# Restructuring of the TensorE routine that computes the first two output tiles of the gate/up and QKV phases

A Trainium2 kernel in raw Bass, reviewed for correctness before it was run.

## The reference

~~~python
import math
import jax, jax.numpy as jnp
from jax import lax
import numpy as np
import jax
import jax.numpy as jnp
D_MODEL = 1024
BATCH = 1
SEQ = 256
DEPTH = 2
HEAD_DIM = 64
N_Q_HEADS = 8
N_KV_HEADS = 2
GQA_GROUP = N_Q_HEADS // N_KV_HEADS
ATTN_WIDTH = N_Q_HEADS * HEAD_DIM
KV_WIDTH = N_KV_HEADS * HEAD_DIM
N_CONV_GROUPS = 8
CONV_WIDTH = N_CONV_GROUPS * HEAD_DIM
MIX_WIDTH = ATTN_WIDTH + CONV_WIDTH
CONV_K = 3
WINDOW = 128
BLOCK = 128
D_FF = 2816
NORM_EPS = 1e-6
Q_END = ATTN_WIDTH
K_END = Q_END + KV_WIDTH
V_END = K_END + KV_WIDTH
CB_END = V_END + CONV_WIDTH
CC_END = CB_END + CONV_WIDTH
CH_END = CC_END + CONV_WIDTH
IN_WIDTH = CH_END
def rms_norm(x, gain):
    xf = x.astype(jnp.float32)
    inv = lax.rsqrt(jnp.mean(xf * xf, axis=-1, keepdims=True) + NORM_EPS)
    return (xf * inv).astype(x.dtype) * gain
def swiglu(h, w_gate, w_up, w_down):
    return (jax.nn.silu(h @ w_gate) * (h @ w_up)) @ w_down
def alibi_slopes(n_heads):
    return jnp.exp2(-8.0 * jnp.arange(1, n_heads + 1, dtype=jnp.float32) / n_heads)
def short_conv(b_gate, c_gate, h_conv, conv_w):
    u = c_gate * h_conv
    w = conv_w.astype(u.dtype)[:, None, :]
    y = lax.conv_general_dilated(
        u, w, window_strides=(1,), padding=[(CONV_K - 1, 0)],
        dimension_numbers=("NWC", "WIO", "NWC"), feature_group_count=CONV_WIDTH)
    return b_gate * y
def sliding_window_attention(q, k, v, sink):
    bsz, seq = q.shape[0], q.shape[1]
    nb = seq // BLOCK
    qb = q.reshape(bsz, nb, BLOCK, N_KV_HEADS, GQA_GROUP, HEAD_DIM)
    kb = k.reshape(bsz, nb, BLOCK, N_KV_HEADS, HEAD_DIM)
    vb = v.reshape(bsz, nb, BLOCK, N_KV_HEADS, HEAD_DIM)
    pad = ((0, 0), (1, 0), (0, 0), (0, 0), (0, 0))
    k_band = jnp.concatenate([jnp.pad(kb, pad)[:, :-1], kb], axis=2)
    v_band = jnp.concatenate([jnp.pad(vb, pad)[:, :-1], vb], axis=2)
    scale = 1.0 / math.sqrt(HEAD_DIM)
    scores = jnp.einsum("bnqkgd,bnskd->bnkgqs", qb, k_band).astype(jnp.float32) * scale
    qi = jnp.arange(BLOCK)[:, None]
    kj = jnp.arange(2 * BLOCK)[None, :]
    dist = qi + BLOCK - kj
    in_window = (dist >= 0) & (dist < WINDOW)
    blk = jnp.arange(nb)[:, None, None]
    mask = in_window[None] & ((blk > 0) | (kj[None] >= BLOCK))
    slopes = alibi_slopes(N_Q_HEADS).reshape(N_KV_HEADS, GQA_GROUP)
    bias = -slopes[:, :, None, None] * dist.astype(jnp.float32)[None, None]
    scores = scores + bias[None, None]
    mask_b = mask[None, :, None, None]
    scores = jnp.where(mask_b, scores, -jnp.inf)
    sink_l = sink.astype(jnp.float32).reshape(1, 1, N_KV_HEADS, GQA_GROUP, 1, 1)
    m = jnp.maximum(jnp.max(scores, axis=-1, keepdims=True), sink_l)
    p = jnp.where(mask_b, jnp.exp(scores - m), 0.0)
    denom = jnp.sum(p, axis=-1, keepdims=True) + jnp.exp(sink_l - m)
    probs = (p / denom).astype(v.dtype)
    out = jnp.einsum("bnkgqs,bnskd->bnqkgd", probs, v_band)
    return out.reshape(bsz, seq, ATTN_WIDTH)
def first_inputs(seed: int = 0) -> dict:
    key = jax.random.key(seed)
    ks = jax.random.split(key, 20)
    f32 = jnp.float32
    def w(k, shape, fan_in):
        return jax.random.normal(k, shape, f32) * (fan_in ** -0.5)
    def gain(k, shape):
        return 1.0 + 0.05 * jax.random.normal(k, shape, f32)
    return {
        "x": jax.random.normal(ks[0], (BATCH, SEQ, D_MODEL), f32),
        "ffn1_norm": gain(ks[1], (DEPTH, D_MODEL)),
        "ffn1_wg": w(ks[2], (DEPTH, D_MODEL, D_FF), D_MODEL),
        "ffn1_wu": w(ks[3], (DEPTH, D_MODEL, D_FF), D_MODEL),
        "ffn1_wd": w(ks[4], (DEPTH, D_FF, D_MODEL), D_FF),
        "mix_norm": gain(ks[5], (DEPTH, D_MODEL)),
        "w_in": w(ks[6], (DEPTH, D_MODEL, IN_WIDTH), D_MODEL),
        "conv_w": w(ks[7], (DEPTH, CONV_K, CONV_WIDTH), CONV_K),
        "attn_sink": 0.5 * jax.random.normal(ks[8], (DEPTH, N_Q_HEADS), f32),
        "w_out": w(ks[9], (DEPTH, MIX_WIDTH, D_MODEL), MIX_WIDTH),
        "ffn2_norm": gain(ks[10], (DEPTH, D_MODEL)),
        "ffn2_wg": w(ks[11], (DEPTH, D_MODEL, D_FF), D_MODEL),
        "ffn2_wu": w(ks[12], (DEPTH, D_MODEL, D_FF), D_MODEL),
        "ffn2_wd": w(ks[13], (DEPTH, D_FF, D_MODEL), D_FF),
        "final_norm": gain(ks[14], (D_MODEL,)),
    }
def first_block(x, ffn1_norm, ffn1_wg, ffn1_wu, ffn1_wd, mix_norm, w_in, conv_w,
              attn_sink, w_out, ffn2_norm, ffn2_wg, ffn2_wu, ffn2_wd, final_norm):
    bsz, seq, _ = x.shape
    for l in range(DEPTH):
        x = x + 0.5 * swiglu(rms_norm(x, ffn1_norm[l]), ffn1_wg[l], ffn1_wu[l], ffn1_wd[l])
        h = rms_norm(x, mix_norm[l])
        z = h @ w_in[l]
        q = z[..., :Q_END].reshape(bsz, seq, N_Q_HEADS, HEAD_DIM)
        k = z[..., Q_END:K_END].reshape(bsz, seq, N_KV_HEADS, HEAD_DIM)
        v = z[..., K_END:V_END].reshape(bsz, seq, N_KV_HEADS, HEAD_DIM)
        attn_out = sliding_window_attention(q, k, v, attn_sink[l])
        conv_out = short_conv(z[..., V_END:CB_END], z[..., CB_END:CC_END],
                              z[..., CC_END:CH_END], conv_w[l])
        x = x + jnp.concatenate([attn_out, conv_out], axis=-1) @ w_out[l]
        x = x + 0.5 * swiglu(rms_norm(x, ffn2_norm[l]), ffn2_wg[l], ffn2_wu[l], ffn2_wd[l])
    return rms_norm(x, final_norm)
DEPTH_2 = 1
N_META = 16
GRID_W = 64
EPS = 1e-6
MLA_HEADS = 8
MLA_NOPE = 128
MLA_ROPE = 64
MLA_V = 128
MLA_Q_RANK = 256
MLA_KV_RANK = 256
MLA_WIDTH = MLA_HEADS * MLA_V
ROPE_BASE = 10000.0
Q_BLOCK = 128
NA_HEADS = 16
NA_HEAD_DIM = 64
NA_WIDTH = NA_HEADS * NA_HEAD_DIM
NA_WIN_R = 8
NA_WIN_C = 16
D_INNER = MLA_WIDTH + NA_WIDTH
IN_SIZES = (MLA_Q_RANK, MLA_KV_RANK, MLA_ROPE, MLA_WIDTH, NA_WIDTH, NA_WIDTH, NA_WIDTH, NA_WIDTH)
D_IN_PROJ = sum(IN_SIZES)
def _rmsnorm(x, w):
    xf = x.astype(jnp.float32)
    y = xf * lax.rsqrt(jnp.mean(xf * xf, axis=-1, keepdims=True) + EPS)
    return (y * w.astype(jnp.float32)).astype(x.dtype)
def _rope(x, cos, sin):
    x1, x2 = jnp.split(x.astype(jnp.float32), 2, axis=-1)
    return jnp.concatenate([x1 * cos - x2 * sin, x2 * cos + x1 * sin], axis=-1).astype(x.dtype)
def _mla(q_lat, kv_lat, k_pe, w_uq, w_ukv, q_lat_w, kv_lat_w, qn_w, qpe_w, kn_w, kpe_w):
    B, L, _ = q_lat.shape
    q = (_rmsnorm(q_lat, q_lat_w) @ w_uq).reshape(B, L, MLA_HEADS, MLA_NOPE + MLA_ROPE)
    kv = (_rmsnorm(kv_lat, kv_lat_w) @ w_ukv).reshape(B, L, MLA_HEADS, MLA_NOPE + MLA_V)
    q_nope, q_pe = q[..., :MLA_NOPE], q[..., MLA_NOPE:]
    k_nope, v = kv[..., :MLA_NOPE], kv[..., MLA_NOPE:]
    q_nope = _rmsnorm(q_nope, qn_w)
    k_nope = _rmsnorm(k_nope, kn_w)
    pos = jnp.arange(L, dtype=jnp.float32)
    inv_freq = ROPE_BASE ** (-(jnp.arange(0, MLA_ROPE, 2, dtype=jnp.float32) / MLA_ROPE))
    ang = pos[:, None] * inv_freq[None, :]
    cos, sin = jnp.cos(ang), jnp.sin(ang)
    q_pe = _rope(_rmsnorm(q_pe, qpe_w), cos[None, :, None, :], sin[None, :, None, :])
    k_pe = _rope(_rmsnorm(k_pe, kpe_w), cos[None], sin[None])
    scale = (MLA_NOPE + MLA_ROPE) ** -0.5
    n_blk = -(-L // Q_BLOCK)
    pad = n_blk * Q_BLOCK - L
    qn = jnp.pad(q_nope, ((0, 0), (0, pad), (0, 0), (0, 0)))
    qn = qn.reshape(B, n_blk, Q_BLOCK, MLA_HEADS, MLA_NOPE).transpose(1, 0, 2, 3, 4)
    qp = jnp.pad(q_pe, ((0, 0), (0, pad), (0, 0), (0, 0)))
    qp = qp.reshape(B, n_blk, Q_BLOCK, MLA_HEADS, MLA_ROPE).transpose(1, 0, 2, 3, 4)
    def block(args):
        qn_b, qp_b = args
        s = (jnp.einsum('bqhd,bkhd->bhqk', qn_b, k_nope)
             + jnp.einsum('bqhr,bkr->bhqk', qp_b, k_pe))
        p = jax.nn.softmax(s.astype(jnp.float32) * scale, axis=-1).astype(v.dtype)
        return jnp.einsum('bhqk,bkhd->bqhd', p, v)
    o = lax.map(block, (qn, qp))
    o = o.transpose(1, 0, 2, 3, 4).reshape(B, n_blk * Q_BLOCK, MLA_WIDTH)
    return o[:, :L]
def _na(q, k, v, q_w, k_w, rel_bias, meta_bias):
    B, L, _ = q.shape
    n_real = L - N_META
    rows = n_real // GRID_W
    win_r = min(NA_WIN_R, rows)
    n_win = win_r * NA_WIN_C
    scale = NA_HEAD_DIM ** -0.5
    q = _rmsnorm(q.reshape(B, L, NA_HEADS, NA_HEAD_DIM), q_w)
    k = _rmsnorm(k.reshape(B, L, NA_HEADS, NA_HEAD_DIM), k_w)
    v = v.reshape(B, L, NA_HEADS, NA_HEAD_DIM)
    q_meta, k_meta, v_meta = q[:, :N_META], k[:, :N_META], v[:, :N_META]
    q_grid = q[:, N_META:].reshape(B, rows, GRID_W, NA_HEADS, NA_HEAD_DIM)
    k_grid = k[:, N_META:].reshape(B, rows, GRID_W, NA_HEADS, NA_HEAD_DIM)
    v_grid = v[:, N_META:].reshape(B, rows, GRID_W, NA_HEADS, NA_HEAD_DIM)
    cols = np.arange(GRID_W)
    c0 = np.clip(cols - NA_WIN_C // 2, 0, GRID_W - NA_WIN_C)
    col_idx_np = c0[:, None] + np.arange(NA_WIN_C)[None, :]
    col_idx = jnp.asarray(col_idx_np, dtype=jnp.int32)
    dc_idx = jnp.asarray(col_idx_np - cols[:, None] + (NA_WIN_C - 1), dtype=jnp.int32)
    meta_b = meta_bias.astype(jnp.float32)[None, :, None, :]
    def row_block(args):
        r, q_row = args
        r0 = jnp.clip(r - win_r // 2, 0, rows - win_r)
        k_rows = lax.dynamic_slice_in_dim(k_grid, r0, win_r, axis=1)
        v_rows = lax.dynamic_slice_in_dim(v_grid, r0, win_r, axis=1)
        k_win = k_rows[:, :, col_idx]
        v_win = v_rows[:, :, col_idx]
        dr_idx = r0 + jnp.arange(win_r, dtype=jnp.int32) - r + (NA_WIN_R - 1)
        bias = rel_bias[:, dr_idx[None, :, None], dc_idx[:, None, :]]
        s_win = (jnp.einsum('bqhd,brqchd->bhqrc', q_row, k_win).astype(jnp.float32) * scale
                 + bias.astype(jnp.float32)[None])
        s_meta = jnp.einsum('bqhd,bmhd->bhqm', q_row, k_meta).astype(jnp.float32) * scale + meta_b
        s = jnp.concatenate([s_win.reshape(B, NA_HEADS, GRID_W, n_win), s_meta], axis=-1)
        p = jax.nn.softmax(s, axis=-1).astype(v.dtype)
        p_win = p[..., :n_win].reshape(B, NA_HEADS, GRID_W, win_r, NA_WIN_C)
        p_meta = p[..., n_win:]
        return (jnp.einsum('bhqrc,brqchd->bqhd', p_win, v_win)
                + jnp.einsum('bhqm,bmhd->bqhd', p_meta, v_meta))
    o_grid = lax.map(row_block, (jnp.arange(rows, dtype=jnp.int32), q_grid.transpose(1, 0, 2, 3, 4)))
    o_real = o_grid.transpose(1, 0, 2, 3, 4).reshape(B, n_real, NA_WIDTH)
    s_mm = jnp.einsum('bqhd,bmhd->bhqm', q_meta, k_meta).astype(jnp.float32) * scale + meta_b
    p_mm = jax.nn.softmax(s_mm, axis=-1).astype(v.dtype)
    o_meta = jnp.einsum('bhqm,bmhd->bqhd', p_mm, v_meta).reshape(B, N_META, NA_WIDTH)
    return jnp.concatenate([o_meta, o_real], axis=1)
def second_inputs(seed: int = 0) -> dict:
    key = jax.random.key(seed)
    ks = jax.random.split(key, 20)
    f32 = jnp.float32
    def nrm(k, shape, scale):
        return jax.random.normal(k, shape, f32) * scale
    def gain(k, shape):
        return 1.0 + 0.05 * jax.random.normal(k, shape, f32)
    return {
        "x": jax.random.normal(ks[0], (BATCH, SEQ, D_MODEL), f32),
        "meta_tokens": nrm(ks[1], (N_META, D_MODEL), 1.0),
        "norm_w": gain(ks[2], (DEPTH_2, D_MODEL)),
        "w_in": nrm(ks[3], (DEPTH_2, D_MODEL, D_IN_PROJ), D_MODEL ** -0.5),
        "q_lat_norm_w": gain(ks[4], (DEPTH_2, MLA_Q_RANK)),
        "kv_lat_norm_w": gain(ks[5], (DEPTH_2, MLA_KV_RANK)),
        "w_uq": nrm(ks[6], (DEPTH_2, MLA_Q_RANK, MLA_HEADS * (MLA_NOPE + MLA_ROPE)), MLA_Q_RANK ** -0.5),
        "w_ukv": nrm(ks[7], (DEPTH_2, MLA_KV_RANK, MLA_HEADS * (MLA_NOPE + MLA_V)), MLA_KV_RANK ** -0.5),
        "mla_qn_w": gain(ks[8], (DEPTH_2, MLA_NOPE)),
        "mla_qpe_w": gain(ks[9], (DEPTH_2, MLA_ROPE)),
        "mla_kn_w": gain(ks[10], (DEPTH_2, MLA_NOPE)),
        "mla_kpe_w": gain(ks[11], (DEPTH_2, MLA_ROPE)),
        "na_q_norm_w": gain(ks[12], (DEPTH_2, NA_HEAD_DIM)),
        "na_k_norm_w": gain(ks[13], (DEPTH_2, NA_HEAD_DIM)),
        "na_rel_bias": nrm(ks[14], (DEPTH_2, NA_HEADS, 2 * NA_WIN_R - 1, 2 * NA_WIN_C - 1), 0.5),
        "na_meta_bias": nrm(ks[15], (DEPTH_2, NA_HEADS, N_META), 0.5),
        "w_out": nrm(ks[16], (DEPTH_2, D_INNER, D_MODEL), D_INNER ** -0.5),
    }
def second_block(x, meta_tokens, norm_w, w_in, q_lat_norm_w, kv_lat_norm_w, w_uq, w_ukv,
              mla_qn_w, mla_qpe_w, mla_kn_w, mla_kpe_w, na_q_norm_w, na_k_norm_w,
              na_rel_bias, na_meta_bias, w_out):
    B = x.shape[0]
    meta = jnp.broadcast_to(meta_tokens.astype(x.dtype)[None], (B, N_META, D_MODEL))
    h_res = jnp.concatenate([meta, x], axis=1)
    split_at = [int(s) for s in np.cumsum(IN_SIZES)[:-1]]
    for l in range(DEPTH_2):
        h = _rmsnorm(h_res, norm_w[l])
        proj = h @ w_in[l]
        q_lat, kv_lat, k_pe, g_mla, na_q, na_k, na_v, g_na = jnp.split(proj, split_at, axis=-1)
        y_mla = _mla(q_lat, kv_lat, k_pe, w_uq[l], w_ukv[l], q_lat_norm_w[l], kv_lat_norm_w[l],
                     mla_qn_w[l], mla_qpe_w[l], mla_kn_w[l], mla_kpe_w[l]) * jax.nn.silu(g_mla)
        y_na = _na(na_q, na_k, na_v, na_q_norm_w[l], na_k_norm_w[l],
                   na_rel_bias[l], na_meta_bias[l]) * jax.nn.silu(g_na)
        h_res = h_res + jnp.concatenate([y_mla, y_na], axis=-1) @ w_out[l]
    return h_res[:, N_META:]
def setup_inputs(seed=0):
    out = dict(first_inputs(seed))
    for name, value in second_inputs(seed + 1).items():
        if name != "x":
            out[name + "_2"] = value
    return out
def reference(
    x, ffn1_norm, ffn1_wg, ffn1_wu, ffn1_wd, mix_norm, w_in, conv_w, attn_sink, w_out,
    ffn2_norm, ffn2_wg, ffn2_wu, ffn2_wd, final_norm, meta_tokens_2, norm_w_2, w_in_2,
    q_lat_norm_w_2, kv_lat_norm_w_2, w_uq_2, w_ukv_2, mla_qn_w_2, mla_qpe_w_2, mla_kn_w_2,
    mla_kpe_w_2, na_q_norm_w_2, na_k_norm_w_2, na_rel_bias_2, na_meta_bias_2, w_out_2,
):
    x = first_block(
        x, ffn1_norm, ffn1_wg, ffn1_wu, ffn1_wd, mix_norm, w_in, conv_w, attn_sink, w_out,
        ffn2_norm, ffn2_wg, ffn2_wu, ffn2_wd, final_norm,
    )
    return second_block(
        x, meta_tokens_2, norm_w_2, w_in_2, q_lat_norm_w_2, kv_lat_norm_w_2, w_uq_2, w_ukv_2,
        mla_qn_w_2, mla_qpe_w_2, mla_kn_w_2, mla_kpe_w_2, na_q_norm_w_2, na_k_norm_w_2,
        na_rel_bias_2, na_meta_bias_2, w_out_2,
    )
_drawn_inputs = setup_inputs
def setup_inputs(seed=0):
    import zlib
    import numpy as np
    out = dict(_drawn_inputs(seed))
    spreads = {}
    factors = {'attn_sink': 4.513,
     'norm_w_2': 6.012,
     'q_lat_norm_w_2': 8.0,
     'kv_lat_norm_w_2': 8.0,
     'mla_qn_w_2': 8.0,
     'mla_qpe_w_2': 8.0,
     'mla_kn_w_2': 8.0,
     'mla_kpe_w_2': 8.0,
     'na_q_norm_w_2': 8.0,
     'na_k_norm_w_2': 8.0,
     'na_meta_bias_2': 3.65}
    for name, (base, spread) in spreads.items():
        noise = np.random.default_rng([zlib.crc32(name.encode()), seed]).standard_normal(out[name].shape)
        drawn = base * np.exp(spread * noise) if base else spread * noise
        out[name] = jnp.asarray(drawn.astype(out[name].dtype))
    for name, factor in factors.items():
        out[name] = (out[name] * factor).astype(out[name].dtype)
    return out
~~~

## The kernel before

This version passed the check below.

Parts that the change does not touch are left out, as marked.

~~~python
from contextlib import ExitStack
import numpy as np
import concourse.bass as bass
from concourse import mybir
F32 = mybir.dt.float32
F32R = mybir.dt.float32r
ACT = mybir.ActivationFunctionType
ALU = mybir.AluOpType
AX_X = mybir.AxisListType.X
P = 128
D = 1024
KT = D // P
T = 256
META = 16
TM = T + META
LAYERS = 2
FF = 2816
FT = FF // P
EPS = 1e-6
MASKED = -1e30
HEADS, HD, BLK = 8, 64, 128
QT = HEADS * HD // P
CT = 4
MH, MN, MR = 8, 128, 64
NH = 16
GW, WR, WC = 64, 4, 16
RELR, RELC = 15, 31
SLOTS = 4
PRIME = 1
LEAD = SLOTS - 1
PT8 = 8 * P
HALF = FT // 2
PTD = HALF * P
GU, DN, QKV, CONV, WOUT = 2 * FT, 2 * KT, QT + 2, 3 * CT, KT
# ... lines 35 to 55 left out
PHASES, LAYER_USES = plan_layer()
MLA_PIECES = 2 + 1 + 2 + 2 + 2 + 2 + 1 + 8
NA_PIECES = 24
FILL = 8 + 8
FILL0 = MLA_PIECES + NA_PIECES
SECOND = FILL0 + FILL + 8
# ... lines 62 to 77 left out
MIX_ORDER = [*range(QT, QT + CT - 1), *range(QT), QT + CT - 1]
LAG = 1
NORM_WIDTH = {"kv": 256, "kpe": 64, "ql": 256, "kn": 128, "qn": 128, "qpe": 64, "naq": 64, "nak": 64}
TOKENS = {"kv": TM, "kpe": TM, "ql": T, "kn": TM, "qn": T, "qpe": T, "naq": T, "nak": TM, "gate": T}
G_NORM = 0
G_CONV = G_NORM + 8 * KT
G_SINK = G_CONV + LAYERS * CT * 3
G_HEAD = G_SINK + LAYERS * HEADS
HEAD_GAIN = {"kv": 0, "ql": 2, "kn": 4, "qn": 5, "kpe": 6, "qpe": 7, "naq": 8, "nak": 9}
SMALL = G_HEAD + 10
def build(nc, xT, metaT, w8, wd, small, mats, btab, rope, colmask, metabias, relbias, out):
    with ExitStack() as ctx:
        def sem(name):
            return ctx.enter_context(nc.semaphore(name))
        def sb(name, shape, dt=F32, stack=ctx):
            return stack.enter_context(nc.sbuf_tensor(name, shape, dt))
# ... lines 94 to 97 left out
        hhi = sb("h_hi", [P, KT * TM + P - META], F32R)
        hlo = sb("h_lo", [P, KT * TM + P - META], F32R)
        sq = sb("squares", [P, 2, TM])
        h32 = sb("h_32", [P, 4, TM])
# ... lines 102 to 106 left out
        S = sb("scores_sb", [P, 2, 3 * BLK])
        Pr = sb("probs", [P, 2, 3 * BLK])
        PT = sb("probs_T", [P, 2, 3 * BLK])
# ... lines 110 to 136 left out
        with ExitStack() as second:
# ... lines 138 to 142 left out
            V = sb("v_heads", [P, 3, D], F32, second)
# ... lines 144 to 148 left out
        bank = [ctx.enter_context(nc.psum_tensor(f"bank{i}", [P, 512], F32)) for i in range(8)]
        SCORE, TRANS, OUT, SUM = 4, (5, 7), (6, 1), 7
        raw_full = [sem(f"raw_full{s}") for s in range(SLOTS)]
        hi_ready = [sem(f"hi_ready{s}") for s in range(SLOTS)]
        lo_ready = [sem(f"lo_ready{s}") for s in range(SLOTS)]
        w_used = [sem(f"w_used{s}") for s in range(SLOTS)]
        x_loaded = [sem(f"x_loaded{p}") for p in range(2)]
        g_loaded = sem("g_loaded")
# ... lines 157 to 161 left out
        ln_done, rstd_done = sem("ln_done"), sem("rstd_done")
        h32_done, h_hi, h_lo = sem("h32_done"), sem("h_hi_done"), sem("h_lo_done")
        x_ready = [sem(f"x_ready{p}") for p in range(2)]
        gate_scaled = [sem(f"gate_scaled{p}") for p in range(2)]
# ... lines 166 to 199 left out
        def wait_output(eng, outs, n):
            piece = outs[n][2]
            if ends_piece(outs, n):
                eng.wait_ge(w_used[piece % SLOTS], uses2(piece))
            else:
                eng.wait_ge(pj_done, mid_outputs(outs, n))
        C_LOADS = 16 * 5
# ... lines 207 to 299 left out
        def _(act):
# ... lines 301 to 303 left out
            def split(slot, cols, count):
                act.wait_ge(raw_full[slot], count * 16)
                act.wait_ge(w_used[slot], count - 1)
                act.activation(whi[:, slot, 0:cols], raw[:, slot, 0:cols], ACT.Copy).then_inc(hi_ready[slot], 1)
            def split_ahead(name, nxt, l, i, j=0, last=True):
                ph, t = PHASES[name], i + LEAD
                if last and t >= ph.pieces:
# ... lines 311 to 332 left out
            def gate_up(name, nxt, l, w):
# ... lines 334 to 348 left out
                with act.Fori(0, GU // SLOTS - 1) as j:
                    lap(j, False)
                lap(0, True)
            def down(name, nxt, l, q):
                act.preload_act_table_set("natural_log_exp_and_others")
# ... lines 354 to 364 left out
                with act.Fori(0, DN // SLOTS - 1) as j:
                    lap(j, False)
                lap(0, True)
            def qkv(l):
                for i in range(LEAD):
# ... lines 370 to 501 left out
            def attention(v0, units, scale, from_psum):
                for i in range(units + 2):
# ... lines 504 to 516 left out
                    if not from_psum and i % 2 and m < 8:
                        act.wait_ge(w_used[(FILL0 + m) % SLOTS], uses2(FILL0 + m))
                        gate_tanh(8 + m, bank[6 + m % 2][:, 0:T])
            projections(MLA, ST_MLA)
            act.preload_act_table_set("exp_and_others")
            attention(0, 2 * MH, MLA_SCALE, True)
            act.preload_act_table_set("natural_log_exp_and_others")
            projections(NA, ST_NA)
            act.preload_act_table_set("exp_and_others")
            attention(2 * MH, 2 * NH, 1.0, False)
            for i in range(8):
                y_high(8 + i)
# ... lines 529 to 531 left out
        def _(dve):
            for s in (*lo_ready, *gate_scaled, *up_scaled, *g_mul, *x_ready, s_add, o_done, cc_done, u_done, m_done):
                dve.sem_inc(s, PRIME)
            def split(slot, cols, count):
                dve.wait_ge(hi_ready[slot], count)
                dve.tensor_tensor(wlo[:, slot, 0:cols], raw[:, slot, 0:cols],
                                  whi[:, slot, 0:cols].bitcast(F32), ALU.subtract).then_inc(lo_ready[slot], 1)
            def split_ahead(name, nxt, l, i, j=0, last=True):
                ph, t = PHASES[name], i + LEAD
                if last and t >= ph.pieces:
# ... lines 542 to 548 left out
            def low(q, k, slot):
                dve.wait_ge(h_hi, q * KT + k + 1)
                h = bass.ds(k * TM, T)
                dve.tensor_tensor(hlo[:, h], h32[:, slot, 0:T], hhi[:, h].bitcast(F32), ALU.subtract)\
                   .then_inc(h_lo, 1)
            def norm(q, n=T):
                dve.wait_ge(rstd_done, q + 1)
                for k in range(KT + 1):
# ... lines 557 to 560 left out
                    if k > 0:
                        dve.wait_ge(h_hi, q * KT + k)
                        c = (k - 1) * TM
                        dve.tensor_tensor(hlo[:, c:c + n], h32[:, (k - 1) % 4, 0:n], hhi[:, c:c + n].bitcast(F32),
                                          ALU.subtract).then_inc(h_lo, 1)
            def gate_up(name, nxt, l, w, q):
                n11 = l * (2 * HALF) + w * HALF
                def lap(j, last):
                    for r in range(SLOTS):
                        i = r if not last else GU - SLOTS + r
                        p = r // 2
                        count = n11 + j + 1 + (HALF - 1 if last else 0)
                        dve.wait_ge(w_used[r], uses(name, i, l, j))
                        if r % 2 == 0:
                            if p == 0:
# ... lines 576 to 590 left out
                with dve.Fori(0, GU // SLOTS - 1) as j:
                    lap(j, False)
                lap(0, True)
            def down(name, nxt, l, q):
                def lap(j, last):
                    for r in range(SLOTS):
                        i = r if not last else DN - SLOTS + r
                        split_ahead(name, nxt, l, i, j, last)
                        if r % 2:
                            p, o2 = r // 2, j if not last else KT // 2 - 1
                            dve.wait_ge(w_used[r], uses(name, i, l, j))
                            xo = x[:, o2 * 2 + p, 0:T]
                            dve.scalar_tensor_tensor(out=xo, in0=bank[4 + p][:, 0:T], scalar=0.5, in1=xo,
# ... lines 604 to 607 left out
                with dve.Fori(0, DN // SLOTS - 1) as j:
                    lap(j, False)
                lap(0, True)
            def qkv(l):
                rstd = rs[:, 0, 0:T]
                dst = [q32[:, j, :] for j in range(QT)] + [k32[:], m32[:, 0, :]]
                dve.wait_ge(rstd_done, l * 3 + 2)
                for i in range(QKV):
                    dve.wait_ge(w_used[PHASES["qkv"].slot(i)], uses("qkv", i, l))
                    dve.tensor_tensor(dst[i], bank[i % 4][:, 0:T], rstd, ALU.mult).then_inc(qkv_done, 1)
                    if i < LEAD:
# ... lines 619 to 658 left out
            def gated(l, jj):
                i = 3 * jj + 2
                dve.wait_ge(w_used[PHASES["conv"].slot(i)], uses("conv", i, l))
                dve.wait_ge(y_step, (l * CT + jj) * 6 + (6 + PRIME))
                dve.tensor_tensor(m32[:, jj % 2], bank[0][:, 0:T], ya[:], ALU.mult).then_inc(m_done, 1)
            def conv(l):
                dve.wait_ge(b_loaded, 16)
                dve.wait_ge(const_set, 2)
                for i in range(CONV):
# ... lines 668 to 673 left out
                    if 0 <= i - 1 < HEADS:
                        denominators(l * HEADS + i - 1, 2 * (i - 1), 2 * i, True)
                    if 0 <= i - 3 < HEADS:
                        out_first(l, i - 3)
# ... lines 678 to 682 left out
                    if kind == 0:
                        dve.wait_ge(w_used[slot], count)
                        dve.wait_ge(rs2_done, l + 1)
                        dve.wait_ge(u_done, c + PRIME)
                        dve.tensor_tensor(cc32[:], bank[2][:, 0:T], rs[:, 1, 0:T], ALU.mult).then_inc(cc_done, 1)
                    if kind == 1:
                        dve.wait_ge(w_used[slot], count)
                        dve.wait_ge(cc_done, c + (1 + PRIME))
                        dve.wait_ge(y_step, c * 6 + PRIME)
# ... lines 692 to 696 left out
            def wout(l, q):
                for o in range(KT):
                    dve.wait_ge(w_used[PHASES["wout"].slot(o)], uses("wout", o, l))
                    xo = x[:, o, 0:T]
                    dve.tensor_tensor(xo, bank[2 + o % 2][:, 0:T], xo, ALU.add).then_inc(x_ready[o % 2], 1)
# ... lines 702 to 757 left out
            def projections(outs, st):
                for n in range(len(outs) + LAG + 3):
# ... lines 760 to 775 left out
                    if g is not None and outs[st["groups"][g][0]][0] in latw:
                        for i in st["groups"][g]:
# ... lines 778 to 781 left out
                            dve.tensor_tensor(ylo[:, off + k * wid:off + (k + 1) * wid], h32[:, c, 0:wid],
                                              yhi[:, off + k * wid:off + (k + 1) * wid].bitcast(F32), ALU.subtract)\
                               .then_inc(h_lo, 1)
                    g = st["done_at"].get(n - LAG)
                    if g is not None:
# ... lines 787 to 789 left out
                            c = st["latent"].get(i, st["ropes"].get(i))
                            if i in st["ropes"] and c >= 2:
                                dve.wait_ge(rope_done, c - 1)
                            gain = G_HEAD + HEAD_GAIN[kind] + (k if kind in latw else 0)
                            nt = TOKENS[kind]
                            ins = dve.scalar_tensor_tensor(
                                out=normed_dst(kind, k, c), in0=bank[i % 4][:, 0:nt], scalar=sml[:, gain:gain + 1],
                                in1=rs[:, g % 2, 0:nt], op0=ALU.mult, op1=ALU.mult)
                            ins.then_inc(pj_taken, 1)
                    i = n - LAG
                    if 0 <= i < len(outs):
                        kind, k, _ = outs[i]
                        if kind in ("uv", "nav"):
                            c, tt = divmod(k, 3)
                            np_ = P if tt < 2 else META
                            wait_output(dve, outs, i)
                            dve.tensor_copy(V[0:np_, tt, c * 512:(c + 1) * 512], bank[out_bank(outs, i)][0:np_, :])\
                               .then_inc(pj_taken, 1)
                        if kind == "gate":
                            wait_output(dve, outs, i)
                            dve.tensor_copy(sgate[:, k], bank[i % 4][:, 0:T]).then_inc(pj_taken, 1)
                    if outs is NA and 0 <= n - 3 < 8:
                        y_low(n - 3)
                    if outs is NA and 0 <= n - 1 < 8:
                        y_product(n - 1, bank[4 + (n - 1) % 2])
                    for piece in pieces[1:]:
                        split2(piece + LEAD)
            def out_second(v, width, dst):
                dve.wait_ge(pv_done, LAYERS * HEADS + v + 1)
                dve.wait_ge(rec_done, LAYERS * HEADS + v + 1)
                dve.tensor_scalar(dst, bank[4 + v % 2][:, 0:width], rec[:, v % 32:v % 32 + 1], None, ALU.mult)\
                   .then_inc(o_done, 1)
            def attention(v0, units, width, mla):
                for i in range(units + 3):
                    m = i // 2
                    if i < units:
                        v = v0 + i
                        h, t = i // 2, i % 2
                        c = v % 32
                        dve.wait_ge(sc_done, LAYERS * HEADS + v + 1)
                        if mla:
                            dve.reduce_max(mx[:, c:c + 1], bank[v % 2][:, 0:TM], AX_X).then_inc(mx_done, 1)
                        else:
                            if t == 0:
                                dve.wait_ge(rel_ready, h + 1)
                            if i >= 2:
                                dve.wait_ge(exp_done, LAYERS * HEADS + v - 1)
                            dve.scalar_tensor_tensor(
                                out=S[:, v % 2, 0:T], in0=bank[v % 2][:, 0:T], scalar=HD ** -0.5,
                                in1=rel[:, h % 2, 2 - 2 * t:6 - 2 * t, :].rearrange("p r c -> p (r c)"),
                                op0=ALU.mult, op1=ALU.add).then_inc(s_add, 1)
                            dve.scalar_tensor_tensor(
                                out=S[:, v % 2, T:TM], in0=bank[v % 2][:, T:TM], scalar=HD ** -0.5,
                                in1=metab[:, h, :], op0=ALU.mult, op1=ALU.add).then_inc(s_add, 1)
                            dve.wait_ge(s_add, LAYERS * HEADS + 2 * (i + 1) + PRIME)
                            dve.reduce_max(mx[:, c:c + 1], S[:, v % 2, 0:TM], AX_X).then_inc(mx_done, 1)
                        dve.wait_ge(mx_done, LAYERS * HEADS + v + 1)
                        dve.tensor_scalar(nm[:, c:c + 1], mx[:, c:c + 1], -(MLA_SCALE if mla else 1.0), None,
                                          ALU.mult).then_inc(nm_done, 1)
                    if i >= 1 and i <= units:
                        v = v0 + i - 1
                        denominators(LAYERS * HEADS + v, v % 32, v % 32 + 1, False)
                    if i >= 3:
                        h, t = (i - 3) // 2, (i - 3) % 2
                        out_second(v0 + i - 3, width, O32[:, t, h * width:(h + 1) * width])
                    if mla and i % 2 and m < 8:
                        silu(m, m, sgate[:, m], silu_all)
                    if not mla and i % 2 and m < FILL:
                        split2(FILL0 + m + LEAD)
                    m = i // 2 - 1
                    if not mla and i % 2 == 0 and 0 <= m < FILL:
                        if m < 8:
                            silu(8 + m, m, bank[6 + m % 2][:, 0:T], fill_taken)
                        else:
                            piece, o = FILL0 + m, m - 8
                            dve.wait_ge(w_used[piece % SLOTS], uses2(piece))
                            dve.tensor_tensor(x[:, o, 0:T], bank[6 + m % 2][:, 0:T], x[:, o, 0:T], ALU.add)\
                               .then_inc(fill_taken, 1)
            projections(MLA, ST_MLA)
            attention(0, 2 * MH, P, True)
            projections(NA, ST_NA)
            attention(2 * MH, 2 * NH, HD, False)
            for i in range(10):
                if i < 8:
                    y_product(8 + i, bank[2 + i % 4])
                if i >= 2:
                    y_low(8 + i - 2)
            for o in range(8):
                piece = FILL0 + FILL + o
                split2(piece + LEAD)
                dve.wait_ge(w_used[piece % SLOTS], uses2(piece))
                dve.wait_ge(fill_taken, FILL)
                dve.tensor_tensor(x[:, o, 0:T], bank[(0, 1, 6, 7)[o % 4]][:, 0:T], x[:, o, 0:T], ALU.add)\
                   .then_inc(res_done, 1)
        @block.tensor
        def _(pe):
            for s in w_used:
                pe.sem_inc(s, PRIME)
            def product(o, slot, t, xh, xl, first, last, n=P):
                h, lo = whi[:, slot, t * P:(t + 1) * P], wlo[:, slot, t * P:(t + 1) * P]
                pe.matmul(o, h, xh, start=first, stop=False)
                pe.matmul(o, h, xl, start=False, stop=False)
                return pe.matmul(o, lo, xh, start=False, stop=last)
            def hcols(k, n=T):
                return hhi[:, k * TM:k * TM + n], hlo[:, k * TM:k * TM + n]
            def tile8(o, slot, n=T):
                for k in range(KT):
                    mm = product(o, slot, k, *hcols(k, n), k == 0, k == KT - 1)
                mm.then_inc(w_used[slot], 1)
            def first_pair(ready, q):
                for k in (*range(KT - 1), KT - 1):
                    for o in range(2) if k == KT - 1 else (0,):
                        if k == 0:
                            ready(0)
                        pe.wait_ge(h_lo, q * KT + k + 1)
                        mm = product(bank[o][:, 0:T], o, k, *hcols(k), k == 0, k == KT - 1)
                        if k == KT - 1:
                            mm.then_inc(w_used[o], 1)
                    if k == KT - 2:
                        ready(1)
                        sum_norm(q)
                        for k1 in range(KT - 1):
                            product(bank[1][:, 0:T], 1, k1, *hcols(k1), k1 == 0, False)
            def sum_norm(q, n=T, first=True, steps=KT - 1):
                pe.wait_ge(acc_step, q * 7 + steps)
                pe.matmul(bank[SUM][:, 0:n], ones[:], acc[:, 0:n], start=first, stop=False)
                pe.wait_ge(sq_done[1], q * 4 + 4)
                pe.matmul(bank[SUM][:, 0:n], ones[:], sq[:, 1, 0:n], start=False, stop=True).then_inc(sum_done, 1)
            def sum_squares(p, count, first, last, n, total, lhs):
                pe.wait_ge(sq_done[p], count)
                pe.matmul(bank[total][:, 0:n], lhs, sq[:, p, 0:n], start=first, stop=last)\
                  .then_inc(sq_used[p], 1)
            def gate_up(name, l, w, q):
                n11 = l * (2 * HALF) + w * HALF
                def ready(r, j):
                    pe.wait_ge(lo_ready[r], uses(name, r, l, j))
                    pe.wait_ge((up_scaled if r % 2 else gate_scaled)[r // 2], n11 + (j + PRIME))
                first_pair(lambda r: ready(r, 0), q)
                for r in (2, 3):
                    ready(r, 0)
                    tile8(bank[r][:, 0:T], r)
                with pe.Fori(1, GU // SLOTS) as j:
                    for r in range(SLOTS):
                        ready(r, j)
                        tile8(bank[r][:, 0:T], r)
            def down(name, l, w, q):
                n11 = l * (2 * HALF) + w * HALF
                def lap(j):
                    for r in range(SLOTS):
                        p, half = r // 2, r % 2
                        pe.wait_ge(lo_ready[r], uses(name, r, l, j))
                        if half == 0:
                            pe.wait_ge(x_ready[p], (q * 4 - 4) + (j + PRIME))
                        pe.wait_ge(g_lo[0], n11 + (HALF + 1) // 2 if half == 0 else n11 + HALF)
                        pe.wait_ge(g_lo[1], n11 + HALF // 2 if half == 0 else n11 + HALF)
                        for k in range(HALF):
                            f = half * HALF + k
                            mm = product(bank[4 + p][:, 0:T], r, k, ghi[:, f, :], glo[:, f, :], f == 0, f == FT - 1)
                        mm.then_inc(w_used[r], 1)
                with pe.Fori(0, DN // SLOTS) as j:
                    lap(j)
            def qkv(l, q):
                first_pair(lambda i: pe.wait_ge(lo_ready[PHASES["qkv"].slot(i)], uses("qkv", i, l)), q)
                for i in range(2, QKV):
                    slot = PHASES["qkv"].slot(i)
                    pe.wait_ge(lo_ready[slot], uses("qkv", i, l))
                    if i >= 4:
                        pe.wait_ge(qkv_done, l * QKV + i - 3)
                    tile8(bank[i % 4][:, 0:T], slot)
            def scores_first(l, h):
                n, j, r = l * HEADS + h, h % QT, h // QT * HD
                pe.wait_ge(qkv_done, l * QKV + QKV - 1)
                pe.wait_ge(s_add, n + PRIME)
                pe.matmul(bank[SCORE][:, 0:BLK], q32[r:r + HD, j, 0:BLK], k32[r:r + HD, 0:BLK], start=True, stop=True)
                pe.matmul(bank[SCORE][:, BLK:3 * BLK], q32[r:r + HD, j, BLK:T], k32[r:r + HD, :], start=True,
                          stop=True).then_inc(sc_done, 1)
            def transpose_first(l, h):
                n = l * HEADS + h
                pe.wait_ge(exp_done, n + 1)
                if h >= 2:
                    pe.wait_ge(pt_done, n - 1 + PRIME)
                for b in range(3):
                    tr = pe.transpose(bank[TRANS[h % 2]][:, b * BLK:(b + 1) * BLK], Pr[:, h % 2, b * BLK:(b + 1) * BLK], ident)
                tr.then_inc(tr_done, 1)
            def pv_first(l, h):
                n, c = l * HEADS + h, h // QT * HD
                pe.wait_ge(v_done, l + 1)
                pe.wait_ge(pt_done, n + (1 + PRIME))
                if h >= 2:
                    pe.wait_ge(o_done, n - 1 + PRIME)
                pt, o = PT[:, h % 2], bank[OUT[h % 2]]
                pe.matmul(o[:, 0:HD], pt[:, 0:BLK], v32[:, 0, c:c + HD], start=True, stop=True)
                pe.matmul(o[:, HD:2 * HD], pt[:, BLK:2 * BLK], v32[:, 0, c:c + HD], start=True, stop=False)
                pe.matmul(o[:, HD:2 * HD], pt[:, 2 * BLK:3 * BLK], v32[:, 1, c:c + HD], start=False,
                          stop=True).then_inc(pv_done, 1)
            def conv(l):
                pe.wait_ge(c_loaded, C_LOADS)
                for i in range(CONV):
                    jj, kind = i // 3, i % 3
                    slot = PHASES["conv"].slot(i)
                    if i < HEADS:
                        scores_first(l, i)
                    if i == 1:
                        pe.wait_ge(qkv_done, l * QKV + QKV)
                        for t in range(2):
                            tr = pe.transpose(bank[OUT[0]][:, t * P:(t + 1) * P], m32[:, 0, t * P:(t + 1) * P], ident)
                        tr.then_inc(vt_done, 1)
                    if i == CONV - 1:
                        pe.wait_ge(o_done, (l + 1) * HEADS + PRIME)
                        for j in range(QT):
                            for t in range(2):
                                tr = pe.transpose(bank[4 + j][:, t * P:(t + 1) * P],
                                                  O32[:, t, j * P:(j + 1) * P], ident)
                            tr.then_inc(ot_done, 1)
                    pe.wait_ge(lo_ready[slot], uses("conv", i, l))
                    if i == 0:
                        pe.wait_ge(qkv_done, l * QKV + QKV - 1)
                    pe.wait_ge([cc_done, u_done, m_done][kind], l * CT + (jj + PRIME))
                    tile8(bank[(2, 3, 0)[kind]][:, 0:T], slot)
                    if 0 <= i - 1 < HEADS:
                        transpose_first(l, i - 1)
                    if 0 <= i - 2 < HEADS:
                        pv_first(l, i - 2)
            def wout(l, q):
                for i in range(2):
                    slot = PHASES["wout"].slot(i)
                    pe.wait_ge(lo_ready[slot], uses("wout", i, l))
                pe.wait_ge(u_done, (l + 1) * CT + PRIME)
                s0, s1 = PHASES["wout"].slot(0), PHASES["wout"].slot(1)
                for n, k in enumerate(MIX_ORDER):
                    pe.wait_ge(mix_lo, l * 8 + n + 1)
                    a = product(bank[2][:, 0:T], s0, k, ghi[:, k, :], glo[:, k, :], n == 0, n == KT - 1)
                    b = product(bank[3][:, 0:T], s1, k, ghi[:, k, :], glo[:, k, :], n == 0, n == KT - 1)
                a.then_inc(w_used[s0], 1)
                b.then_inc(w_used[s1], 1)
                for o in range(2, KT):
                    slot = PHASES["wout"].slot(o)
                    pe.wait_ge(lo_ready[slot], uses("wout", o, l))
                    pe.wait_ge(x_ready[o % 2], q * 4 + (o // 2 + PRIME - 4))
                    for k in range(KT):
                        mm = product(bank[2 + o % 2][:, 0:T], slot, k, ghi[:, k, :], glo[:, k, :], k == 0, k == KT - 1)
                    mm.then_inc(w_used[slot], 1)
            pe.wait_ge(const_set, 2)
            pe.wait_ge(pad_set, 2)
            with pe.Fori(0, LAYERS) as l:
# ... lines 1035 to 1040 left out
                down("dn2", l, 1, l * 3 + 3)
            sum_norm(6)
            pe.wait_ge(rstd_done, 7)
            for k in range(1, KT - 2, 2):
                sum_squares(1, 7 * 4 + k // 2 + 1, k == 1, False, TM, SUM, ones[:])
            sum_norm(7, TM, False, 4)
            def begin(piece):
                pe.wait_ge(lo_ready[piece % SLOTS], uses2(piece))
            def run(outs, n):
# ... lines 1050 to 1052 left out
                if kind == "kv":
                    if k == 0:
                        begin(0)
                        begin(1)
                        for i in range(KT):
                            pe.wait_ge(h_lo, 7 * KT + i + 1)
                            for a in range(2):
                                mm = product(bank[a][:, 0:TM], a, i, *hcols(i, TM), i == 0, i == KT - 1)
                                if i == KT - 1:
                                    mm.then_inc(w_used[a], 1)
                    return
                if kind in ("kpe", "ql", "naq", "nak", "gate"):
                    begin(piece)
                    for i in range(KT):
                        mm = product(o[:, 0:TOKENS[kind]], slot, i, *hcols(i, TOKENS[kind]), i == 0, i == KT - 1)
                elif kind in ("kn", "qn", "qpe"):
                    src, wid = latw["kv" if kind == "kn" else "ql"]
                    if k % 4 == 0:
                        begin(piece)
                    if k == 0:
                        pe.wait_ge(h_lo, 8 * KT + (2 if kind == "kn" else 4))
                    for i in range(2):
                        c = src + i * wid
                        mm = product(o[:, 0:TOKENS[kind]], slot, 2 * (k % 4) + i, yhi[:, c:c + wid],
                                     ylo[:, c:c + wid], i == 0, i == 1)
                elif kind == "uv":
# ... lines 1079 to 1081 left out
                    if k == 0:
                        pe.wait_ge(h_lo, 8 * KT + 2)
                        pe.wait_ge(pad_set, 4)
                    for i in range(2):
                        c = latw["kv"][0] + i * TM + tt * P
                        wh, wl = whi[:, slot, i * 512:(i + 1) * 512], wlo[:, slot, i * 512:(i + 1) * 512]
                        pe.matmul(o[:], yhi[:, c:c + P], wh, start=i == 0, stop=False)
                        pe.matmul(o[:], ylo[:, c:c + P], wh, start=False, stop=False)
                        mm = pe.matmul(o[:], yhi[:, c:c + P], wl, start=False, stop=i == 1)
                else:
                    tt = k % 3
                    def values(kp_, tile):
                        s = (piece - 3 + kp_) % SLOTS
                        for i in range(2):
                            c = (2 * kp_ + i) * TM + tile * P
                            b = bank[out_bank(outs, n - tt + tile)]
                            wh, wl = whi[:, s, i * 512:(i + 1) * 512], wlo[:, s, i * 512:(i + 1) * 512]
                            pe.matmul(b[:], hhi[:, c:c + P], wh, start=kp_ + i == 0, stop=False)
                            pe.matmul(b[:], hlo[:, c:c + P], wh, start=False, stop=False)
                            mm = pe.matmul(b[:], hhi[:, c:c + P], wl, start=False, stop=kp_ == 3 and i == 1)
                        return mm
                    if tt == 0:
                        for kp_ in range(3):
                            begin(piece - 3 + kp_)
                            for tile in range(3):
                                mm = values(kp_, tile)
                            mm.then_inc(w_used[(piece - 3 + kp_) % SLOTS], 1)
                        begin(piece)
                    mm = values(3, tt)
                mm.then_inc(w_used[slot] if last else pj_done, 1)
            def sums_of(outs, st, n):
                g = st["done_at"].get(n)
# ... lines 1114 to 1122 left out
            def projections(outs, st):
                for n in range(len(outs) + LAG + 2):
# ... lines 1125 to 1133 left out
                    if i in st["ropes"]:
                        c, nt = st["ropes"][i], TOKENS[outs[i][0]]
                        pe.wait_ge(pj_taken, st["n0"] + i + 1)
                        if c >= 1:
                            pe.wait_ge(rt_done, c)
                        pe.matmul(bank[SCORE][:, 0:nt], rot, S[:, c % 2, 0:nt], start=True, stop=True)\
                          .then_inc(rot_done, 1)
                    if outs is NA and n < 8:
# ... lines 1142 to 1157 left out
            def values_of(v, h, width):
# ... lines 1159 to 1161 left out
                c = slice(h * width, (h + 1) * width)
                pe.matmul(o, pt[:, 0:BLK], V[:, 0, c], start=True, stop=False)
                pe.matmul(o, pt[:, BLK:2 * BLK], V[:, 1, c], start=False, stop=False)
                pe.matmul(o, pt[0:META, 2 * BLK:3 * BLK], V[0:META, 2, c], start=False, stop=True)\
                  .then_inc(pv_done, 1)
            def fill(m, half):
# ... lines 1168 to 1174 left out
                for k in range(4 * half, 4 * half + 4):
                    xh, xl = hcols(k) if m < 8 else (yhi[:, k * T:(k + 1) * T], ylo[:, k * T:(k + 1) * T])
                    mm = product(bank[6 + m % 2][:, 0:T], piece % SLOTS, k, xh, xl, k == 0, k == KT - 1)
                if half:
                    mm.then_inc(w_used[piece % SLOTS], 1)
            def attention(v0, units, width, mla):
                for i in range(units + 3):
                    if i < units:
# ... lines 1183 to 1189 left out
                        if mla:
                            r = h % 2 * MR
                            pe.matmul(o, qn[:, h, tok], kn[:, h, :], start=True, stop=False)
                            pe.matmul(o, qp[r:r + MR, h // 2, tok], kp[r:r + MR, :], start=False, stop=True)\
                              .then_inc(sc_done, 1)
                        else:
                            r = h % 2 * HD
                            pe.matmul(o, qn[r:r + HD, h // 2, tok], kn[r:r + HD, h // 2, :], start=True, stop=True)\
                              .then_inc(sc_done, 1)
                    if not mla and i // 2 < FILL:
# ... lines 1200 to 1204 left out
            def y_tiles(o, slot, y0):
                for k in range(KT):
                    y = slice((y0 + k) * T, (y0 + k + 1) * T)
                    mm = product(o, slot, k, yhi[:, y], ylo[:, y], k == 0, k == KT - 1)
                mm.then_inc(w_used[slot], 1)
            projections(MLA, ST_MLA)
            pe.wait_ge(rope_done, 1 + MH // 2)
            pe.wait_ge(pj_taken, len(MLA))
            attention(0, 2 * MH, P, True)
            projections(NA, ST_NA)
            pe.wait_ge(pj_taken, len(MLA) + len(NA))
            pe.wait_ge(y_done, 8)
            attention(2 * MH, 2 * NH, HD, False)
            pe.wait_ge(o_done, LAYERS * HEADS + 2 * MH + 2 * NH + PRIME)
            for j in range(4):
# ... lines 1220 to 1223 left out
            for k in range(KT):
# ... lines 1225 to 1228 left out
                for o in range(2):
                    slot, y = (FILL0 + FILL + o) % SLOTS, slice((8 + k) * T, (9 + k) * T)
                    mm = product(bank[o][:, 0:T], slot, k, yhi[:, y], ylo[:, y], k == 0, k == KT - 1)
                    if k == KT - 1:
                        mm.then_inc(w_used[slot], 1)
            for o in range(2, 8):
                piece = FILL0 + FILL + o
# ... lines 1236 to 1263 left out
MLA, NA = mla_outputs(), na_outputs()
ST_MLA = structure(MLA, 0, 0, 0, 0)
ST_NA = structure(NA, len(MLA), len(ST_MLA["groups"]), len(ST_MLA["normed"]), MLA_PIECES)
MLA_SCALE = float(np.float32((MN + MR) ** -0.5))
# ... lines 1268 to 1282 left out
def kernel(**inputs):
# ... lines 1284 to 1363 left out
    arrays = {k: np.ascontiguousarray(v) for k, v in arrays.items()}
    nc = bacc.Bacc("TRN2", target_bir_lowering=False, num_devices=1)
    args = [nc.dram_tensor(k, v.shape, F32, kind="ExternalInput").ap() for k, v in arrays.items()]
    out = nc.dram_tensor("out_T", (KT, P, T), F32, kind="ExternalOutput").ap()
# ... lines 1368 to 1371 left out
~~~

## The change

The routine `first_pair` produces output tiles 0 and 1 while the input is still arriving chunk by chunk, and it fits the sum-of-squares matmuls in between. The rewrite replaces one loop full of conditions on `k` with straight code. Tile 0 takes chunks 0 to 6 as they land, then the norm total is formed, tile 1 takes the same seven chunks, and both tiles finish with the last chunk behind one wait.

~~~diff
--- before.py
+++ after.py
@@ -896,21 +896,20 @@
                 for k in range(KT):
                     mm = product(o, slot, k, *hcols(k, n), k == 0, k == KT - 1)
                 mm.then_inc(w_used[slot], 1)
             def first_pair(ready, q):
-                for k in (*range(KT - 1), KT - 1):
-                    for o in range(2) if k == KT - 1 else (0,):
-                        if k == 0:
-                            ready(0)
-                        pe.wait_ge(h_lo, q * KT + k + 1)
-                        mm = product(bank[o][:, 0:T], o, k, *hcols(k), k == 0, k == KT - 1)
-                        if k == KT - 1:
-                            mm.then_inc(w_used[o], 1)
-                    if k == KT - 2:
-                        ready(1)
-                        sum_norm(q)
-                        for k1 in range(KT - 1):
-                            product(bank[1][:, 0:T], 1, k1, *hcols(k1), k1 == 0, False)
+                ready(0)
+                for k in range(KT - 1):
+                    pe.wait_ge(h_lo, q * KT + k + 1)
+                    product(bank[0][:, 0:T], 0, k, *hcols(k), k == 0, False)
+                ready(1)
+                sum_norm(q)
+                for k in range(KT - 1):
+                    product(bank[1][:, 0:T], 1, k, *hcols(k), k == 0, False)
+                pe.wait_ge(h_lo, q * KT + KT)
+                for o in range(2):
+                    mm = product(bank[o][:, 0:T], o, KT - 1, *hcols(KT - 1), False, True)
+                    mm.then_inc(w_used[o], 1)
             def sum_norm(q, n=T, first=True, steps=KT - 1):
                 pe.wait_ge(acc_step, q * 7 + steps)
                 pe.matmul(bank[SUM][:, 0:n], ones[:], acc[:, 0:n], start=first, stop=False)
                 pe.wait_ge(sq_done[1], q * 4 + 4)
~~~

## The check

The check is the build for the chip, then a run in the instruction-level simulator with its race detector on. The run must end, and the outputs must be finite and agree with the reference within bounds. The ways it can end:

A. it passes
B. a data race: two accesses to the same memory (SBUF, PSUM or DRAM) that nothing orders, a PSUM bank conflict among them
C. a semaphore race: a wait that different increments can meet, or an increment or clear that is not ordered with a wait and can change what the wait sees
D. deadlock or hang: instructions wait on each other for ever, whether the build finds the cycle, the simulator stops, or the run times out
E. NaN or inf turns up in an output or on the way
F. wrong values: finite, but they differ from the reference by more than the check allows
G. a read of memory that was never written or still holds another tile's data, or an access out of bounds
H. the build refuses the kernel: no space, an operand or instruction that the hardware rules do not allow, or a check of the builder such as low-precision accumulation
I. the chip stops the program with an error

## The review, before the run

Only `first_pair` changes. It runs on the tensor queue three times per layer body (two `gate_up` calls and `qkv`), six times in all over `pe.Fori(0, LAYERS)`. The question is whether the emitted stream is the same, so both versions are unrolled with KT = 8.

**Old stream.** `ready(0)` comes first. For k = 0..6 there is a wait `h_lo >= 8q+k+1` and a product into bank 0 with `first = (k == 0)` and `last = False`. After k = 6 come `ready(1)`, `sum_norm(q)`, and seven products into bank 1. At k = 7, o = 0 waits `h_lo >= 8q+8`, multiplies into bank 0 with `last = True` and increments `w_used[0]`. Then o = 1 repeats the same wait, finishes bank 1 and increments `w_used[1]`.

**New stream.** `ready(0)`, the same seven wait/product pairs, `ready(1)`, `sum_norm(q)`, and the same seven products into bank 1. Then `pe.wait_ge(h_lo, q * KT + KT)` appears once, followed by products for o = 0 and o = 1 with `False, True`, each with its increment. The order is equal. The one difference is the second wait on `8q+8`, so `h_lo` waits fall from 9 to 8 per call.

**The dropped wait (least trusted place).** It stood on the same queue, on the same semaphore, at the same value, behind a wait already met. Nothing in the code shown lowers `h_lo`: the producers only do `.then_inc(h_lo, 1)`. The remaining wait precedes the bank 0 product, and bank 1's product follows on the same queue, so reads of `hhi` and `hlo` chunk 7 stay ordered after the DVE write of `hlo`, which itself follows the DVE's wait on `h_hi`. `tile8` already issues many products without a wait for each. The stationary operand of slot 1 was covered earlier by `ready(1)`.

**Accumulation flags.** Each bank gets 8 × 3 = 24 matmuls. `start` is true only on the first of k = 0, and `stop` only on the third of k = 7. The literals `False, True` equal `k == 0, k == KT - 1` at k = 7. `sum_norm` uses bank 7, so its `start=first` cannot clear the open group in bank 0; the Trainium skill's PSUM page limits that clear to the one bank written.

**Semaphore counts.** `w_used[0]` and `w_used[1]` each rise by one per call, on the last matmul of their tile, as before. The DVE waits through `uses(...)` therefore see the same values. `sum_done` still rises once per call. `h_lo` targets run 1..8 for q = 0 and 41..48 for q = 5, matching one increment per chunk from `low`.

**Deadlock.** `sum_norm` waits for `acc_step >= 7q+7` and `sq_done[1] >= 4q+4` at the same point as before, after chunk 6 and before chunk 7. `ready(1)` sits at the same place too, so no new cycle across engines can form.

**Buffer reuse.** In `gate_up`, `ready(0)` waits on `gate_scaled` for VectorE's reads of the earlier gate tiles in bank 0, and `ready(1)` waits on `up_scaled` for its reads of the earlier up tiles in bank 1. In `qkv` the lambda waits on `lo_ready`, as before. Neither guard moved past its first matmul: `ready(0)` precedes k = 0, and `ready(1)` precedes bank 1's first product.

**Python details.** `product(o, slot, t, xh, xl, first, last)` receives `bank[o][:, 0:T], o, KT - 1, *hcols(KT - 1), False, True`, so the positions match. `mm` is the returned third matmul in both passes of the loop. `sum_norm` is defined later in the same scope and resolved at the call, as before. With `q` a loop expression, `q * KT + KT` equals the old `q * KT + k + 1` at k = 7.

**Numerics and memory.** Chunk order within each bank is unchanged, so the fp32 sums are the same. No buffer, shape, dtype or slice changed.

Chances: A 97%, B 0.7%, C 0.5%, D 0.7%, E 0.1%, F 0.4%, G 0.2%, H 0.3%, I 0.1%.

Forecast: A.

## The result

The version passed the check.

## Why

Only `first_pair` changed, and unrolling it with `KT = 8` gives the same matmuls in the same order. The passing run agrees with that trace. Variants named below as slips are not run.

**The dropped wait.** Each call used to pass nine `h_lo` waits: seven for chunks 0 to 6, then two at chunk 7 with the same target. The new code passes eight. `pe.wait_ge(h_lo, q * KT + KT)` stands before both final products, so bank 1's product follows a wait already met on the same queue. The shown producers only raise `h_lo`, through `.then_inc(h_lo, 1)`, so a met target stays met. Writing `q * KT + KT - 1` instead would have waited only for chunk 6. Both products could then have read `hhi` and `hlo` of chunk 7 before they were written.

**The two guards of tile 1.** `ready(1)` stands after chunk 6 of tile 0 and before the first product into `bank[1]`, as before. In `gate_up` it waits on `lo_ready[1]` and `up_scaled[0]`. The first covers the split weights in slot 1, and the second covers the bank whose earlier result VectorE reads. Moving it below the second `for k in range(KT - 1)` loop would have put seven chunks of matmuls ahead of both waits.

**Accumulation across the split.** Each bank takes 8 × 3 = 24 matmuls. The start flag is true only on the first matmul of `k == 0`, and the stop flag only on the third matmul of chunk 7. The final call passes `*hcols(KT - 1), False, True`, which equals what the old conditions gave at k = 7. Passing `True` for `first` there would on a chip have restarted the group and lost chunks 0 to 6 without an error. Between the halves, `sum_norm(q)` starts a group in `bank[SUM]`, which is bank 7. The Trainium skill's PSUM page says such a start clears written-bits only in the bank it writes, so the open group in bank 0 is kept.

**Semaphore counts.** `mm.then_inc(w_used[o], 1)` is inside `for o in range(2)`, so slots 0 and 1 each gain one per call, on the last matmul of their tile. One step of indentation to the left would have raised only slot 1. The VectorE wait `dve.wait_ge(w_used[r], uses(name, i, l, j))` for slot 0 would then have come up short and stalled.

**Waits inside `sum_norm`.** It waits for `acc_step` and `sq_done[1]` at the same point in the queue: after chunk 6 of tile 0, before tile 1, and before the wait for chunk 7. No wait between engines moved, so no new cycle can arise from this routine.

The evidence does not settle whether the rewrite changes speed, since no timing is shown. Several call sites and producers are in lines left out, so the call count per layer is inferred from `q` and from `sum_norm(6)` after the layer loop.

## On a chip

The change gives TensorE the same matmuls in the same order with one redundant wait fewer, so from the code it adds no new dependence on chip timing. The Trainium skill's PSUM page says that the chip raises no error when one group's start clears another's bits, so a run there still needs its numbers compared with the reference; no chip run is shown.

## The review in hindsight

The forecast was right. The deciding step was unrolling both versions side by side and finding one difference, the second wait on `8q+8`. It then closed that difference with a stated reason: the removed wait was "on the same queue, on the same semaphore, at the same value, behind a wait already met", and nothing shown lowers the semaphore.

The review also checked what a flattening of conditions can disturb: the literal start and stop flags, the place of `ready(1)`, and the increment inside the `o` loop. One statement is firmer than its basis. "Three times per layer body" leans on call sites in lines left out, although the argument per call does not depend on that count.

## What to carry to other kernels

When a loop full of conditions is rewritten as straight code, unroll both forms and compare the emitted waits, matmuls and increments in order. Before dropping a wait, check that the same queue has just passed one on the same semaphore with an equal or higher target and that nothing lowers that semaphore in between. Where an accumulation group is split over two pieces of code, check that the start flag appears only in the first piece, that work in between starts its own group in another bank, and that each tile keeps its own completion increment.
